# A change to a kernel

A Trainium2 kernel in raw Bass. Each change is traced through the code before it is run; then its result is given, and at the end why.

## The inputs

From the reference program:

~~~python
D_MODEL = 1024
BATCH = 1
SEQ = 256
DEPTH = 1
A_HEADS = 8
A_HEAD_DIM = 128
IDX_HEADS = 8
IDX_DIM = 64
TOPK_MAX = 256
Q_BLOCK = 128
REL_BUCKETS = 32
REL_MAX_DIST = 128
B_HEADS = 8
B_HEAD_DIM = D_MODEL // B_HEADS
B_CHUNK = 64
C_HEADS = 4
C_QK_DIM = 256
C_V_DIM = 512
C_CHUNK = 128
N_GROUPS = 4
EXPERTS_PER_GROUP = 8
N_EXPERTS = N_GROUPS * EXPERTS_PER_GROUP
EXPERT_TOPK = 2
D_EXPERT = 512
EPS = 1e-6
A_WIDTH = A_HEADS * A_HEAD_DIM
B_WIDTH = B_HEADS * B_HEAD_DIM
C_QK_WIDTH = C_HEADS * C_QK_DIM
C_V_WIDTH = C_HEADS * C_V_DIM
IN_SPLITS = (A_WIDTH, A_WIDTH, A_WIDTH, IDX_HEADS * IDX_DIM, IDX_DIM, IDX_HEADS,
             B_WIDTH, B_WIDTH, B_WIDTH, B_WIDTH,
             C_QK_WIDTH, C_QK_WIDTH, C_V_WIDTH, C_V_WIDTH,
             D_MODEL, D_MODEL, D_MODEL)
N_IN = sum(IN_SPLITS)
DEPTH_2 = 2
N_A = DEPTH_2 // 2
N_B = DEPTH_2 - N_A
D_FF = ((8 * D_MODEL // 3 + 127) // 128) * 128
FFN_RES_SCALE = 0.5
D_A = 2 * D_MODEL
CHUNK = 128
SGU_GROUPS = 8
def setup_inputs(seed=0):
    out = dict(first_inputs(seed))
    for name, value in second_inputs(seed + 1).items():
        if name != "x":
            out[name + "_2"] = value
    return out
def setup_inputs(seed=0):
    import zlib
    import numpy as np
    out = dict(_drawn_inputs(seed))
    spreads = {}
    factors = {'norm2_g': 2.765,
     'hgrn_norm_g': 4.145,
     'router_group_b': 64.0,
     'router_expert_b': 8.0,
     'ffn_norm_2': 3.866,
     'mix_norm_2': 3.916,
     'a_ln_g_2': 33.074,
     'a_ln_b_2': 32.238,
     'a_b_s_2': 4.81,
     'kv_norm_2': 20.349,
     'final_norm_2': 8.328}
    for name, (base, spread) in spreads.items():
        noise = np.random.default_rng([zlib.crc32(name.encode()), seed]).standard_normal(out[name].shape)
        drawn = base * np.exp(spread * noise) if base else spread * noise
        out[name] = jnp.asarray(drawn.astype(out[name].dtype))
    for name, factor in factors.items():
        out[name] = (out[name] * factor).astype(out[name].dtype)
    return out
~~~

## The kernel

This version passes the check below. Parts that the changes do not touch are left out, as marked.

~~~python
from contextlib import ExitStack
import numpy as np
import concourse.bass as bass
from concourse import mybir
F32 = mybir.dt.float32
F32R = mybir.dt.float32r
U32 = mybir.dt.uint32
I32 = mybir.dt.int32
ALU = mybir.AluOpType
ACT = mybir.ActivationFunctionType
AX = mybir.AxisListType.X
NR = 5
NH = 4
NQ = 8
# ... lines 15 to 22 left out
C_ID, C_ONE, C_J, C_SU, C_SL, C_UI, C_IOTA, C_CM = range(0, 1024, 128)
# ... lines 24 to 28 left out
C_QM, C_RANK = 0, 4
# ... lines 30 to 41 left out
    def wait_ge(self, *key):
        if key not in self.at:
            assert self.dry, key
            return
        s, v = self.at[key]
        if self.past.get(id(s), 0) < v:
            self.past[id(s)] = v
            self.e.wait_ge(s.sem, v)
# ... lines 50 to 65 left out
    def __init__(self, n, slot, prev, dst, src, release=None):
        self.n, self.slot, self.prev, self.dst, self.src, self.release = n, slot, prev, dst, src, release
        self.succ, self.final, self.raw, self.after = None, None, None, None
# ... lines 69 to 75 left out
        self.end, self.name, self.kind = info.get("end", False), info.get("name"), info.get("kind")
        self.width = info.get("width", 512)
        self.after = None
# ... lines 79 to 86 left out
def rv(ap):
    return ap.bitcast(F32R)
def v256(ap):
    return ap.rearrange("p (c n) -> p c n", n=256)
def build(nc, a, out, scr):
    with ExitStack() as ctx:
        base = (nc.sbuf_base + 31) // 32 * 32
        placed = [0]
        def mem(off, n):
            placed[0] += 1
            return nc.alloc_sbuf_tensor_at(f"m{placed[0]}", [128, n], F32, offset=base + 4 * off)[:, :]
        def hl(offh, offl, n):
            return rv(v256(mem(offh, n))), rv(v256(mem(offl, n)))
        bank = [ctx.enter_context(nc.psum_tensor(f"bank{i}", [128, 512], F32)) for i in range(8)]
        signals, at, prefix = {}, {}, [""]
        def then_inc(ins, name, *keys, by=1):
            name = prefix[0] + name
            if name not in signals:
                signals[name] = Signal(ctx.enter_context(nc.semaphore(name)))
            s = signals[name]
            s.n += by
            for k in keys:
                at[k] = (s, s.n)
            ins.then_inc(s.sem, by)
        slots = {("raw", i): mem(2048 * i, 2048) for i in range(NR)}
# ... lines 112 to 114 left out
        VT = mem(22144, 128)
        V2 = mem(22272, 32)
        x = mem(22304, 2048).rearrange("p (t n) -> p t n", t=2)
        small = mem(24352, 512)
        KX = mem(53120, 36)
        for i, o in enumerate((31264, 24864, 45600, 48688)):
            slots["ex", i] = mem(o, 2048)
# ... lines 122 to 133 stand in the diff
            slots["half", i] = mem(1024 * i, 1024)
        ex_first = [("ex", i) for i in (9, 10, 0, 1, 2, 3, 4)]
        ex_raw, ex_split = [("raw", i) for i in range(5)], [("ex", i) for i in (5, 7, 6, 8)]
        def K(c, n=128):
            return KC[:, c:c + n]
# ... lines 139 to 147 left out
        def load(dst, src, slot=None, release=None):
            if slot is None:
                kind, n = "raw", NR
                c = counts.get(kind, 0)
                counts[kind] = c + 1
                slot = (kind, c % n)
# ... lines 154 to 158 left out
        def plan_gemm1(name, W, kc, col0, ncols, width=512):
            G[name] = []
            per = 2048 // width
# ... lines 162 to 172 left out
        def plan_gemm2(name, W, kc, cols, evenodd=False):
            G[name] = []
            for g, c in enumerate(cols):
                for k0 in range(0, kc, 8):
                    ld = load(lambda r: r[:, 0:2048].rearrange("p (k n) -> p k n", n=256),
                              W[k0 * 128:(k0 + 8) * 128, c:c + 256].rearrange("(k p) n -> p k n", p=128))
                    for b in range(2):
                        v = ld.raw.rearrange("p (k n) -> p k n", n=256)
# ... lines 181 to 183 left out
        def plan_ada(g, q, slot=None):
            ld = load(lambda r: r.rearrange("p (k n) -> p k n", n=512),
                      a["ada_w"][0][q * 512:(q + 1) * 512, g * 512:(g + 1) * 512].rearrange("(k p) n -> p k n", p=128), slot)
            G["ada", g, q] = [Piece(plan, ld, ld.raw.rearrange("p (k n) -> p k n", n=512), 2048, ada=(g, q))]
        def plan_branch(name, gcol, W, kc, adas):
            for i in range(4):
                plan_gemm2(f"{name}g{i}", win, 8, [gcol + 256 * i])
                plan_gemm2(f"{name}w{i}", W, kc, [256 * i])
                plan_ada(*adas[i])
        def expert_src(e, s):
# ... lines 194 to 201 stand in the diff
                                       for j in range(4)]
            assert not order
        def plan_overflow():
            for e in range(32):
                for s in range(6):
                    OL[e, s] = load(lambda r: r, expert_src(e, s), ("over", s % 2), ("ovu", e, s))
# ... lines 208 to 255 left out
        ld = load(lambda r: r[:, 0:576].rearrange("p (k n) -> p k n", n=72),
                  win[:, IK:IK + 72].rearrange("(k p) n -> p k n", p=128))
# ... lines 258 to 317 left out
        vp, colp, g2p = tiny(24), tiny(16), tiny(8)
# ... lines 319 to 348 left out
        gs = {"A": mem(37152, 512), "B": mem(44064, 512), "C": mem(43552, 512)}
        obT = hl(24864, 31264, 2048)
        cgs = mem(35872, 512)
        ocT = hl(35360, 39456, 4096)
# ... lines 353 to 356 left out
        rj = mem(36896, 512)
        rF = [v256(mem(o, 1024)) for o in (35360, 44576)]
        rC = mem(51424, 128)
        xs = mem(26912, 2048).rearrange("p (t n) -> p t n", t=2)
# ... lines 361 to 378 stand in the diff
        fgain = tiny(8)
        class Norm:
            def __init__(self, name, gain, src, ready, oT=35360, row=None):
                self.name, self.gain, self.src, self.ready = name, gain, src, ready
                self.sq, self.ss, self.half = tiny(4), tiny(2), tiny(2)
                both = mem(oT, 4096)
                self.T = rv(v256(both[:, 0:2048])), rv(v256(both[:, 2048:4096]))
                self.both = rv(both.rearrange("p (h c n) -> p c h n", h=2, c=8))
# ... lines 387 to 454 left out
        where_is = {}
        def tensor(e, w):
# ... lines 457 to 469 left out
            def full(ins, *key):
                then_inc(ins, f"full{where_is[key]}", ("full", key))
            def quads(o, s, m, first=True, last=True):
                for i in range(0, 128, 32):
                    ins = e.matmul(o[i:i + 32], s[:, i:i + 32], m, start=first, stop=last, skip_group_check=True)
                return ins
# ... lines 476 to 524 left out
            def gemm2_wide(name, N):
                for p in walk(name):
                    w.wait_ge(*skey(p, "L"))
                    b = take("m", name, p.b)
                    for k in range(8):
                        w.wait_ge(N.name, k // 2)
                        H, L = parts(p, 128 * k, 128)
# ... lines 532 to 589 left out
            def first():
                o = {}
                for n, p in enumerate(walk("first")):
                    keys = [(p.name, g) for g in groups(p)]
                    w.wait_ge(*skey(p, "L"))
                    if p.k == 0:
                        for j, key in enumerate(keys):
                            o[key] = take(4 + j if n == 2 else "m", *key)
                    step = 256 * len(keys)
                    for j, key in enumerate(keys):
                        if j and n in (1, 4, 7):
                            shift_rows(1, n // 3 + 1)
                        for b in range(2):
                            for i in range(p.m):
                                k = p.k + i
                                w.wait_ge(*h_ready(k))
                                ins = three(o[key][:, 256 * b:256 * b + 256], parts(p, step * i + 256 * j + 128 * b, 128),
                                            (hT[0][:, k, :], hT[1][:, k, :]), k == 0 and b == 0, k == 7, True)
                    used(ins, p, *(keys if p.end else []))
                    if n in (0, 3, 6):
                        shift_rows(0, n // 3 + 1)
                    if n in (1, 4, 7):
                        shift_columns(n // 3 + 1)
# ... lines 613 to 726 left out
            def retention():
                for h in range(4):
                    A = cA[:, 384 * (h % 2):384 * (h % 2) + 384]
                    def part(z, p, lo, hi):
# ... lines 731 to 759 left out
            def slow_turn(name, src, key, chunks):
                w.wait_ge(*key)
                for c in range(0, chunks, 2):
                    turn_pair((name, c // 2), src, c)
                    yield
                yield
            def warm(n, b=None):
                for _ in range(n):
                    e.matmul(bank[where_is["wo", 0, 1] if b is None else b][:, 0:128], K(C_ID), K(C_ONE), start=True, stop=True)
# ... lines 769 to 786 stand in the diff
                w.wait_ge("rWs")
                b = take("s", "rbias")
                for c in range(8):
                    ins = quads(b[:, 0:36], K(C_ONE), rWs[:, c, :], c == 0, c == 7)
                full(ins, "rbias")
            def x_turn(g, ts=(0, 1)):
                for t in ts:
                    w.wait_ge("x1", t, g)
                    b = take("s", "r", g, t)
                    for c in range(4):
                        o = 512 * g + 128 * c
                        ins = e.transpose(b[:, 128 * c:128 * c + 128], x[:, t, o:o + 128], K(C_ID))
# ... lines 799 to 851 left out
            def route():
                w.wait_ge("SEL")
                b = take(3, "rank")
                quads(b[:, 0:32], rC, GW[:, 0, 0:32])
                quads(b[:, 32:64], rC, GW[:, 1, 0:32], last=False)
                full(quads(b[:, 32:64], K(C_ONE), GW[:, 0, 0:32], first=False), "rank")
                b = take(2, "sum")
# ... lines 859 to 886 stand in the diff
                for i in range(2):
                    c = 2 * (s - 4) + i
                    w.wait_ge("taken", ("et", q))
                    for n in range(2):
                        for j, ld in enumerate(XL["set", q, s]):
                            w.wait_ge(*(("ld", ld.n, i) if (q, s) == (NQ - 1, 5) else ("ld", ld.n)))
                            ins = e.matmul(b[n][32 * j:32 * j + 32, :], eT[q % 2][:, 128 * c + 32 * j:128 * c + 32 * j + 32],
                                           ld.raw[:, 1024 * i + 512 * n:1024 * i + 512 * n + 512], start=c == 0, stop=c == 3,
                                           skip_group_check=True)
                    if (q, s, i) == (NQ - 1, 5, 0):
                        warm(8, 4)
                then_inc(ins, "ex_used", ("exu", q, s), ("full", ("ed", q)))
            def y_turn():
                for cp in range(4):
                    b = take("m", "f0", cp)
                    for i in range(4):
                        c, t = 2 * cp + i // 2, i % 2
                        w.wait_ge("y", NQ - 2, t, c // 4)
                        e.matmul(b[:, 128 * i:128 * i + 128], y[t][:, 128 * c:128 * c + 128], K(C_ID), start=i == 0, stop=False,
                                 skip_group_check=True)
            def y_last(n):
                w.wait_ge("finf", NQ - 1, n)
                for c in range(4 * n, 4 * n + 4):
                    ins = e.matmul(bank[where_is["f0", c // 2]][:, 256 * (c % 2):256 * (c % 2) + 256],
                                   (sg if n else hgx)[:, 128 * (c % 4):128 * (c % 4) + 128], ST(NQ - 1).bitcast(F32),
# ... lines 912 to 914 left out
            def experts():
                for q in range(NQ):
                    if q == NQ - 1:
                        held = dict(holder)
                        when(e, w, overflow)
                        holder.clear()
                        holder.update(held)
                    b = take(q % 2, "eu", q, 0)
# ... lines 923 to 928 stand in the diff
                    if q == 0:
                        slot_gates()
                    up(q, 3, b)
                    w.wait_ge("hg", q)
                    b = take(5, "et", q)
                    for c in range(4):
                        ins = e.transpose(b[:, 128 * c:128 * c + 128], hgx[:, c:512:4], K(C_ID))
                    full(ins, "et", q)
                    if q == NQ - 1:
# ... lines 938 to 958 left out
            def overflow():
# ... lines 960 to 967 left out
                for ex in range(32):
                    for kind in range(2):
                        b = [take(2 * kind + t, "og", ex, kind, t) for t in range(2)]
                        for h in range(2):
                            ld = OL[ex, 2 * kind + h]
                            w.wait_ge("ld", ld.n)
                            for i in range(4):
                                k = 4 * h + i
                                w.wait_ge("taken", ("oX", k))
# ... lines 977 to 979 left out
                            then_inc(ins, "used", ("ovu", ex, 2 * kind + h), *[("full", ("og", ex, kind, t)) for t in range(2)])
# ... lines 981 to 999 left out
            def enter(N, part):
                for t in range(2):
                    w.wait_ge(*N.ready[part][t])
# ... lines 1003 to 1014 left out
            def ffn(n, then=None):
# ... lines 1016 to 1046 left out
                def first():
                    held = {z: list(walk(f"f{n}{z}0")) for z in "gu"}
                    o = {}
                    for part in range(2):
                        for z in "gu":
                            for p in held[z]:
                                w.wait_ge(*skey(p, "L"))
                                if part == 0 and p.b == 0:
                                    o[z] = take((4 if z == "g" else 6) if n else "m", p.name, 0)
                                for k in range(4 * part, 4 * part + 4):
                                    w.wait_ge(N.name, k // 2)
                                    ins = three(o[z][:, 256 * p.b:256 * p.b + 256], parts(p, 128 * k, 128),
                                                (N.T[0][:, k, :], N.T[1][:, k, :]), k == 0 and p.b == 0, k == 7, True)
                                if part:
                                    used(ins, p, *([(p.name, 0)] if p.b else []))
                            if part == 0 and z == "g" and n:
                                enter(N, 1)
                            if part == 0 and z == "u" and n == 0:
                                scatter(NQ - 1)
                    if n:
                        row(N, 5)
# ... lines 1068 to 1099 left out
            def stick_logits(j):
# ... lines 1101 to 1104 left out
                def block(h, u):
                    r = slice(64 * (h % 2), 64 * (h % 2) + 64)
                    c = 256 * ((4 * j + h) // 2) + (0, 128, 128)[u]
                    k_ = kk[r, 256 * j + 128 * (u // 2):256 * j + 128 * (u // 2) + 128]
                    n = 3 * PLACE[h] + u
                    return e.matmul(b[n // 4][:, 128 * (n % 4):128 * (n % 4) + 128], k_, qq[r, c:c + 128], start=True,
                                    stop=True, skip_group_check=True)
                block(2, 1)
                then_inc(block(2, 2), "stick", ("szm", j))
# ... lines 1114 to 1289 left out
        def scalar(e, w):
            ticks = Ticks()
            split = [0]
            def inc(ins, what, *keys):
                then_inc(ins, "act_" + what, *keys)
            def taken(ins, *key, also=()):
                then_inc(ins, f"bank{where_is[key]}_act", ("taken", key), *also)
# ... lines 1297 to 1360 left out
            def turned_high(name, T, cp, gain=None):
# ... lines 1362 to 1365 left out
                else:
                    for q in range(2):
                        inc(e.activation(T[0][:, 2 * cp + q, :], b[:, 256 * q:256 * q + 256], ACT.Copy,
                                         scale=gain(2 * cp + q)), "turn", (name + "H", cp))
# ... lines 1370 to 1509 left out
            def x_scaled():
                w.wait_ge(*skey(G["wo"][-1], "used"))
                for i in range(2):
                    w.wait_ge("rrec")
                    inc(e.activation(xs[:, i, :].rearrange("p (k c) -> p k c", k=8), x[:, i, :].rearrange("p (c k) -> p k c", k=8), ACT.Copy,
                                     scale=ssr[:, i:i + 1]), "xs", ("xs", i))
            def gather(g):
                q0, q1 = parts_of[g]
                n = 128 * (q1 - q0)
                per = 1 if g else 2
                for k in range(8):
                    if k // per % 2 == 0:
# ... lines 1522 to 1528 stand in the diff
                        inc(ins, "xg", ("XG", g, k))
            def hidden_high(q):
                for n in range(2):
                    w.wait_ge("full", ("ed", q))
# ... lines 1533 to 1536 left out
            def experts():
                for q in range(NQ):
                    if q == NQ - 1:
# ... lines 1540 to 1545 left out
                    if q > 1:
                        w.wait_ge("exu", q - 2, 5)
# ... lines 1548 to 1671 left out
            def stick():
# ... lines 1673 to 1690 left out
                for step in range(16):
                    if step == 0:
                        w.wait_ge("kk2")
                        for i in range(2):
                            then_inc(e.dma_start(kk_of[1 - i][i], kk_of[i][i]), "dup_in", ("kkd",), by=16)
# ... lines 1696 to 1719 left out
            then_inc(e.dma_start(KC[:, 0:256], a["consts"][:, 0:256]), "id_in", ("ident",), by=16)
            o = 0
            for ap, n in ((a["ada_b"][0], 48), (a["norm1_g"][0], 8)):
                then_inc(e.dma_start(vv0[o:o + n, :], ap.rearrange("(r n) -> r n", n=128)), "rows_in0", ("rows", 0), by=16)
# ... lines 1724 to 1728 left out
            for ap, n in ((a["norm2_g"][0], 8), (a["ffn_norm_2"].rearrange("a b n -> (a b n)"), 32),
                          (a["mix_norm_2"].rearrange("a n -> (a n)"), 16), (a["kv_norm_2"], 8), (a["hgrn_lb_raw"][0], 8)):
                then_inc(e.dma_start(vv0[o:o + n, :], ap.rearrange("(r n) -> r n", n=128)), "rows_in1", by=16)
                o += n
            then_inc(e.dma_start(vv3[0:8, :], a["a_b_s_2"][0]), "rows_in1", by=16)
            then_inc(e.dma_start(vv3[8:9, :], a["hgrn_norm_g"]), "rows_in1", by=16)
            then_inc(e.dma_start(vv3[9:17, :], a["final_norm_g"].rearrange("(r n) -> r n", n=128)), "rows_in1", ("rows", 1),
                     by=16)
# ... lines 1737 to 1755 left out
            first = [p.j for p in G["first"]]
# ... lines 1757 to 1780 left out
            for p in walk("ik"):
# ... lines 1782 to 1785 left out
                then_inc(e.dma_start(ik[64:128], ik[0:64]), "dup_in", ("ik2",), by=16)
# ... lines 1787 to 1909 left out
            then_inc(e.dma_start(out[0, 128:256, 0:512], y[1][:, 0:512]), "out1", ("out_done", 1), by=16)
        acc_free = {7: ("full", ("ada", 6)), 9: ("full", ("ada", 8)), 5: ("full", ("ada", 4)), 11: ("full", ("ada", 10)),
                    6: ("oaL", 1), 8: ("full", ("co", 3, 1)), 10: ("bs", "B", 3)}
        def vector(e, w):
# ... lines 1914 to 1916 left out
            def inc(ins, what, *keys):
                then_inc(ins, "dve_" + what, *keys)
            def taken(ins, *key, also=()):
                then_inc(ins, f"bank{where_is[key]}_dve", ("taken", key), *also)
# ... lines 1921 to 1965 left out
            def run_ada(g, q):
                for p in walk(("ada", g, q)):
# ... lines 1968 to 1970 left out
                    kind, half = g // 2, g % 2
# ... lines 1972 to 1983 left out
                    else:
                        o = (gt1 if kind == 2 else gt2)[:, 512 * half:512 * half + 512]
                        w.wait_ge("gt_b", kind)
# ... lines 1987 to 1999 left out
            def turned_low(name, T, cp, gain=None):
                b = got(name, cp)
                w.wait_ge(name + "H", cp)
                if gain is None:
                    H, L = [z.rearrange("p c n -> p (c n)")[:, 512 * cp:512 * cp + 512] for z in T]
# ... lines 2005 to 2012 left out
            def split_low(name, T, src):
                for i in range(2):
                    w.wait_ge(name + "H", i)
                    H, L = [z.rearrange("p c n -> p (c n)")[:, 1024 * i:1024 * i + 1024] for z in T]
# ... lines 2017 to 2163 left out
            def branch(name):
                for i in range(4):
# ... lines 2166 to 2187 left out
                    if name == "C" and i == 2:
                        b = got("rbias")
                        taken(e.tensor_tensor(rt["bias"], b[:, 0:36], rB, ALU.add), "rbias")
            def mg_low(j):
                w.wait_ge("mgH", j)
                o = slice(512 * j, 512 * j + 512)
                H, L = [z.rearrange("p c n -> p (c n)")[:, o] for z in mgT]
# ... lines 2195 to 2207 stand in the diff
                per = 1 if g else 2
                for k in range(8):
                    if k // per % 2:
# ... lines 2211 to 2217 stand in the diff
                        inc(ins, "xg", ("XG", g, k))
            def router_weights():
                w.wait_ge("cols", 9)
                then(e.scalar_tensor_tensor(out=g2, in0=cols[:, 24:32], scalar=1.0, in1=VT[:, 56:64], op0=ALU.add,
                                            op1=ALU.mult))
                w.wait_ge("colp", 9)
                inc(e.scalar_tensor_tensor(out=g2p, in0=colp[:, 8:16], scalar=1.0, in1=vp[:, 16:24], op0=ALU.add,
                                           op1=ALU.mult), "router", ("g2p",))
                w.wait_ge("router")
                inc(e.tensor_tensor(rWs, rW, cols[:, 16:24].unsqueeze(2).to_broadcast([128, 8, 36]), ALU.mult), "router",
                    ("rWs",))
                inc(e.tensor_tensor(rWg, rW, g2.unsqueeze(2).to_broadcast([128, 8, 36]), ALU.mult), "router", ("rWg",))
# ... lines 2230 to 2233 left out
            def route():
# ... lines 2235 to 2237 left out
                inc(e.tensor_reduce(ssr, s2, AX, ALU.add), "route", ("rss",))
# ... lines 2239 to 2273 left out
                SEL, GT = [GW[:, :, o:o + 32].rearrange("p t (g e) -> p t g e", g=4) for o in (0, 32)]
                hot = Gh.unsqueeze(3).to_broadcast([128, 2, 4, 8])
                w.wait_ge("Gh")
                for t in range(2):
                    ins = e.scalar_tensor_tensor(out=SEL[:, t], in0=R["rep"][:, t, :].unsqueeze(1).to_broadcast([128, 4, 8]),
                                                 scalar=-2e38, in1=Gh[:, t, :].unsqueeze(2).to_broadcast([128, 4, 8]),
                                                 op0=ALU.is_le, op1=ALU.mult)
                inc(ins, "route", ("SEL",))
                inc(e.tensor_tensor(R["g1"], gl, bc(R["m"], 4), ALU.subtract), "route", ("gexp0",))
                inc(e.tensor_tensor(R["d"], R["ing"], bc(R["m8"][:, :, 0:1].rearrange("p t n -> p (t n)"), 8), ALU.subtract),
                    "route", ("d0",))
                inc(e.tensor_scalar(R["sel"], R["rep"], -2e38, None, ALU.is_le), "route", ("sel",))
# ... lines 2286 to 2293 stand in the diff
                w.wait_ge("cm")
                taken(e.tensor_scalar(R["fl"], R["cm"], 32.5, None, ALU.is_gt), "sum")
                w.wait_ge("taken", ("sum",))
                inc(e.tensor_copy(flag.bitcast(I32), R["fl"]), "route", ("gi",))
# ... lines 2298 to 2300 left out
                w.wait_ge("sel")
                then(e.tensor_tensor(R["E"], R["E"], R["sel"], ALU.mult))
                then(e.tensor_reduce(R["den"], R["E"], AX, ALU.add))
                then(e.tensor_tensor(R["den"], R["den"], R["gs"], ALU.mult))
# ... lines 2305 to 2310 stand in the diff
                                      KX[:, C_QM:C_QM + 4].unsqueeze(1).to_broadcast([128, 8, 4]), ALU.mult), "gw")
                w.wait_ge("taken", ("gw",))
                inc(e.tensor_reduce(gw, R["gm"],
                                    AX, ALU.add), "route", ("gw",))
            def experts():
                w.wait_ge("gt", 11)
                for q in range(NQ):
                    if q == NQ - 1:
# ... lines 2319 to 2354 left out
            def overflow():
                for i in range(2):
                    inc(e.tensor_scalar(oD[:, 128 * i:128 * i + 128], K(C_ID), ssr[:, i:i + 1], None, ALU.mult), "over",
                        ("oD", i))
# ... lines 2359 to 2373 left out
                for t in range(2):
                    for n in range(2):
# ... lines 2376 to 2378 left out
                        w.wait_ge("y", NQ - 3, t, n)
# ... lines 2380 to 2429 left out
            def ffn(n, then_=None, keep=False, enters=None):
# ... lines 2431 to 2458 left out
                def ev_up(c):
# ... lines 2460 to 2472 left out
                    H, L = [z.rearrange("p c n -> p (c n)") for z in fb[2 * (c % 2):2 * (c % 2) + 2]]
# ... lines 2474 to 2563 left out
            def stick():
# ... lines 2565 to 2585 left out
                def out_low(j):
                    b = got("sbo", j)
                    w.wait_ge("osH", j)
                    H, L = [z.rearrange("p c n -> p (c n)")[:, 512 * j:512 * j + 512] for z in osT]
# ... lines 2590 to 2611 left out
            first = [p.j for p in G["first"]]
            def gains(c4):
                b = got("shc", c4)
                o = slice(2 * c4, 2 * c4 + 2)
                both, bias = [z[:, 0:16].rearrange("p (s c) -> p s c", s=2)[:, :, o] for z in (cols, VT)]
# ... lines 2617 to 2630 left out
            def h_low(cp):
                w.wait_ge("hG", cp)
                w.wait_ge("hH", cp)
                H, L = [z.rearrange("p c n -> p (c n)")[:, 512 * cp:512 * cp + 512] for z in hT]
# ... lines 2635 to 2654 left out
            raw = VT[:, 120:128]
# ... lines 2656 to 2727 left out
            def f0_entered(N, part):
# ... lines 2729 to 2732 left out
                for t in range(2):
                    w.wait_ge("y", NQ - 1, t, 1)
# ... lines 2735 to 2804 left out
        def gpsimd(e, w):
            ticks = Ticks()
            def inc(ins, what, *keys):
                then_inc(ins, "pool_" + what, *keys)
# ... lines 2809 to 2880 left out
            def branch(name):
                for i in range(4):
                    def ev_out(p):
# ... lines 2884 to 2886 left out
                        w.wait_ge(*(("mg", "A", 3) if name == "B" else ("mg", "B", 3, 0)))
# ... lines 2888 to 2910 left out
            branch("B")
            branch("C")
            when(e, w, lambda: w.wait_ge("ov_y"))
        def sync(e, w):
            split = [0]
            fetched = set()
            def fetch(ld):
                if ld.prev:
                    w.wait_ge(*(ld.prev.release or skey(ld.prev.final, "L")))
# ... lines 2920 to 2926 stand in the diff
                    q = plan[split[0]]
                    split[0] += 1
                    if q.load.final is q and q.load.succ and q.load.succ.n not in fetched:
                        fetch(q.load.succ)
# ... lines 2931 to 2934 left out
            def first(kind, n):
                return next(ld for ld in loads if ld.slot == (kind, n))
            def branch(name):
                for i in range(4):
                    run(f"{name}g{i}")
                    if name == "C" and i == 3:
# ... lines 2941 to 2945 left out
                        fetch(first("pre", 1))
# ... lines 2947 to 2949 left out
                    if g in (4, 10) and q:
                        kind = g // 2
                        if kind == 2:
                            w.wait_ge(*skey(G["Aw3"][-1], "used"))
                        else:
                            w.wait_ge("full", ("ocT", 7))
                        then_inc(e.dma_start(gt1 if kind == 2 else gt2, a["ada_b"][0][kind * 1024:(kind + 1) * 1024]
# ... lines 2957 to 2966 stand in the diff
                            w.wait_ge("taken", ("cd", 3))
                            fetch(first("ex", 4))
            def router_in():
                for dst, src in ((rW[:, :, 0:4], a["router_group_w"][0].rearrange("(k p) n -> p k n", p=128)),
                                 (rW[:, :, 4:36], a["router_expert_w"][0].rearrange("(k p) n -> p k n", p=128)),
                                 (rB[:, 0:4], a["router_group_b"][0].partition_broadcast(128)),
                                 (rB[:, 4:36], a["router_expert_b"][0].partition_broadcast(128))):
                    then_inc(e.dma_start(dst, src), "router_in", ("router",), by=16)
            def overflow():
                w.wait_ge("exu", NQ - 2, 3)
                for ex in range(32):
                    for s in range(6):
                        fetch(OL[ex, s])
                w.wait_ge("ov_y")
            then_inc(e.dma_start(vv2[0:8, :], a["c"][0].rearrange("(r n) -> r n", n=128)), "c_in", ("c",), by=16)
            then_inc(e.dma_start(x, a["x"][0].rearrange("(t p) n -> p t n", p=128)), "x_in", ("x",), by=16)
            for ld in first_loads:
                fetch(ld)
            then_inc(e.dma_start(KC[:, 256:], a["consts"][:, 256:C_N]), "consts_in", by=16)
            then_inc(e.dma_start(KX, a["consts"][:, C_N:]), "consts_in", ("consts",), by=16)
            for i, src in enumerate((a["ada_b"][0][3072:4096], a["ada_b"][0][4096:5120], a["norm2_g"][0])):
                then_inc(e.dma_start(vp[:, 8 * i:8 * i + 8], src.rearrange("(p k) -> p k", k=8)), "vp_in", ("vp",), by=16)
            run("first")
            w.wait_ge("full", ("shc", 3))
            then_inc(e.dma_start(aB[0:32, :], a["rel_bias"]), "rel_in", by=16)
            then_inc(e.dma_start(aO[0:32, :], a["buckets"]), "rel_in", ("rel_bias",), by=16)
            run("bi", "iq", "ik", "aq")
            w.wait_ge("aU")
            then_inc(e.dma_start(scr.ap().rearrange("(h n) -> h n", h=8), aU[0:8, :]), "scr_out", ("scr",), by=16)
# ... lines 2996 to 3001 left out
            then_inc(e.dma_start(aM.rearrange("p (h n) -> p h n", h=8), skew), "skew_in", ("aM",), by=16)
# ... lines 3003 to 3006 left out
            branch("B")
# ... lines 3008 to 3010 left out
            for i in (0, 2):
                fetch(first("pre", i))
            run("wo")
            for pair in (G["wo"][-4:-2], G["wo"][-2:]):
                i = (pair[0].slot + 1) % NH // 2
                assert [(p.slot + 1) % NH for p in pair] == [2 * i, 2 * i + 1]
                w.wait_ge(*skey(pair[1], "used"))
# ... lines 3018 to 3023 stand in the diff
                        when(e, w, overflow)
                    if (q, s) == (NQ - 1, 5):
                        for ld in XL["set", q, s]:
                            w.wait_ge(*ld.prev.release)
                        for i in range(2):
                            for ld in XL["set", q, s]:
                                o = slice(1024 * i, 1024 * i + 1024)
                                then_inc(e.dma_start(ld.raw[:, o], ld.src[:, o]), f"ld_{'last' if i else ''}{ld.slot[0]}{ld.slot[1]}",
                                         ("ld", ld.n, i), by=16)
                        continue
                    for ld in XL["set", q, s]:
                        if ld.n not in fetched:
                            fetch(ld)
# ... lines 3037 to 3039 left out
            w.wait_ge("exu", NQ - 1, 3)
            then_inc(e.dma_start(fg[0], a["final_norm_g"].partition_broadcast(128)), "fg_in0", ("fg", "xf"), by=16)
            for c in range(12):
# ... lines 3043 to 3046 left out
                if c == 4:
# ... lines 3048 to 3050 left out
                    then_inc(e.dma_start(lng, a["a_ln_g_2"][0].partition_broadcast(128)), "ln_in", by=16)
                    then_inc(e.dma_start(lnb, a["a_ln_b_2"][0].partition_broadcast(128)), "ln_in", ("ln_in",), by=16)
# ... lines 3053 to 3061 left out
            then_inc(e.dma_start(fg[1], a["final_norm_2"].partition_broadcast(128)), "fg_in1", ("fg", "out"), by=16)
# ... lines 3063 to 3068 left out
            then_inc(e.dma_start(out[0, 0:128, :], y[0]), "out0", ("out_done", 0), by=16)
            w.wait_ge("out", 1)
            then_inc(e.dma_start(out[0, 128:256, 512:1024], y[1][:, 512:1024]), "out2", ("out_done", 2), by=16)
# ... lines 3072 to 3078 left out
        block = ctx.enter_context(nc.Block())
# ... lines 3080 to 3128 left out
~~~

## The check

Each version is built for the chip and then run in the instruction-level simulator with its race detector on. The run must end, and the outputs must be finite and agree with the reference within bounds. A version can fail by a data race, a semaphore race, a deadlock, NaN or inf, wrong values, a read of memory that it has not written, or a refusal by the build. The simulator fills memory that was never written with NaN and refuses most reads of bytes that still belong to an earlier tile.

## Change 1, to the kernel above

~~~diff
--- before.py
+++ after.py
@@ -122,12 +122,13 @@
         for i in range(2):
             slots["ex", 9 + i] = mem(53184 + 2048 * i, 2048)
         for i in range(2):
-            slots["over", i] = mem((26912, 35360)[i], 2048)
+            slots["over", i] = mem((26912, 36384)[i], 2048)
         slots["ex", 4] = mem(18432 + C_LV, 2048)
         for i in range(4):
             slots["ex", 5 + i] = mem(10240 + 2048 * i, 2048)
-        for i, o in enumerate((37408, 39456, 41504, 43552, 28960)):
+        for i, o in enumerate((37408, 39456, 41504, 43552, 28960, 35360)):
             slots["pre", i] = mem(o, 2048)
+        slots["pre", 6] = [mem(o, 1024) for o in (34336, 47664)]
         for i in range(8):
             slots["ada", i] = mem(35360 + 2048 * i, 2048)
         for i in range(10):
@@ -194,8 +195,10 @@
             W = a[("expert_w_gate", "expert_w_up", "expert_w_down")[s // 2]][0, e]
             return W.rearrange("(p h k) n -> p h (k n)", p=128, h=2)[:, s % 2, :]
         def plan_experts():
-            order = ex_first + [("pre", i) for i in (4, 1, 0, 2)] + ex_raw[:4] + [("pre", 3)] + ex_raw[4:] + ex_split
-            order += (ex_first + ex_raw + ex_split) * 9 + ex_first + ex_raw + ex_split[:3] + ex_raw + ex_first
+            pre = [("pre", i) for i in range(7)]
+            order = ex_first[:6] + pre[5:7] + ex_first[6:] + [pre[4], pre[1], pre[0], pre[2]] + ex_raw[:2] + pre[3:4]
+            order += ex_raw[2:] + ex_split + (ex_first + ex_raw + ex_split) * 9
+            order += ex_raw + ex_first + ex_split[:1] + ex_raw + ex_first
             for q in range(NQ):
                 for s in range(6):
                     XL["set", q, s] = [load(lambda r: r, expert_src(4 * q + j, s), order.pop(0), ("exu", q, s))
@@ -361,18 +364,25 @@
         Z = mem(51064, 360)
         GW = mem(51760, 128).rearrange("p (t n) -> p t n", t=2)
         rk = mem(51888, 64)
-        Sx = mem(33312, 2048).rearrange("p (t n) -> p t n", t=2)
+        S0 = mem(31008, 256).rearrange("p (q t n) -> p q t n", q=1, t=2)
+        S1 = mem(35360, 768).rearrange("p (q t n) -> p q t n", q=3, t=2)
+        S4 = mem(34336, 1024).rearrange("p (q t n) -> p q t n", q=4, t=2)
+        X0 = mem(33312, 1024).rearrange("p (q k n) -> p q k n", q=1, k=8)
+        Xr = mem(36384, 7168).rearrange("p (q k n) -> p q k n", q=NQ - 1, k=8)
+        def Sx(q0, q1):
+            return S4[:, q0 - 4:q1 - 4] if q0 >= 4 else S1[:, q0 - 1:q1 - 1] if q0 else S0
+        def XG(q0, q1):
+            return Xr[:, q0 - 1:q1 - 1] if q0 else X0
         def ST(q):
-            return rv(Sx[:, :, 128 * q:128 * q + 128])
-        XG = mem(35360, 8192).rearrange("p (q k n) -> p q k n", q=NQ, k=8)
+            return rv(Sx(q, q + 1)[:, 0])
         parts_of = [(0, 1), (1, 4), (4, 8)]
         part_with = [0, 1, 1, 1, 2, 2, 2, 2]
         sg, hgx = mem(21504, 512), mem(44064, 512)
         eT = [mem(44576, 512), mem(45088, 512)]
         y = [mem(47664, 1024), mem(50736, 1024)]
         fin = [rv(mem(28960 + 512 * i, 512)) for i in range(4)]
-        oX = v256(mem(37408, 2048))
-        osg, ohg, oT = [[mem(39456 + 1024 * i + 512 * t, 512) for t in range(2)] for i in range(3)]
+        oX = v256(mem(38432, 2048))
+        osg, ohg, oT = [[mem(o + 512 * t, 512) for t in range(2)] for o in (40480, 41504, 33312)]
         oD, oG, of = mem(21504, 256), mem(21760, 64), osg[0]
         fg = [mem(42528, 1024), mem(43552, 1024)]
         nD, fj = mem(19456, 256), mem(19712, 1024)
@@ -769,18 +779,18 @@
             def fill(lo, hi):
                 for j in range(lo, hi):
                     e.matmul(bank[4 + j // 4][:, 128 * (j % 4):128 * (j % 4) + 128], K(C_ID), K(C_ONE), start=True, stop=True)
-            def gather(g, banks):
+            def gather(g, banks, ks=range(8)):
                 q0, q1 = parts_of[g]
                 n = 128 * (q1 - q0)
                 per = 1 if g else 2
-                for k in range(8):
+                for k in ks:
                     if k % per == 0:
                         o = take(banks[k // per % len(banks)], "ga", g, k // per)
                     for i in range(2):
                         w.wait_ge("xs", i)
                         w.wait_ge("Sx", g, i)
-                        ins = e.matmul(o[:, k % per * n:k % per * n + n], xs[:, i, 128 * k:128 * k + 128], Sx[:, i, 128 * q0:128 * q1],
-                                       start=i == 0, stop=i == 1)
+                        ins = e.matmul(o[:, k % per * n:k % per * n + n].rearrange("p (q n) -> p q n", n=128),
+                                       xs[:, i, 128 * k:128 * k + 128], Sx(q0, q1)[:, :, i, :], start=i == 0, stop=i == 1)
                     if k % per == per - 1:
                         full(ins, "ga", g, k // per)
             def router_bias():
@@ -859,28 +869,33 @@
                 quads(b[:, 0:32], K(C_ONE), GW[:, 0, 0:32], last=False)
                 full(quads(b[:, 0:32], K(C_ONE), GW[:, 1, 0:32], first=False), "sum")
                 warm(3)
-                gather(0, (4, 5, 6, 7))
+                gather(0, (4, 5, 6, 7), range(4))
             def slot_gates():
                 w.wait_ge("GT")
+                for g in (1, 2):
+                    w.wait_ge("Sx", g, 1)
                 b = take(1, "gw")
                 for q in range(NQ):
                     for i in range(2):
-                        ins = quads(b[:, 4 * q:4 * q + 4], Sx[:, i, 128 * q:128 * q + 128], GW[:, i, 32 + 4 * q:36 + 4 * q],
+                        ins = quads(b[:, 4 * q:4 * q + 4], Sx(q, q + 1)[:, 0, i, :], GW[:, i, 32 + 4 * q:36 + 4 * q],
                                     i == 0, i == 1)
                 full(ins, "gw")
             def slots_turned(q0, q1):
                 for q in range(q0, q1):
                     b = take(4 + q % 2, "ST", q)
                     for i in range(2):
-                        ins = e.transpose(b[:, 128 * i:128 * i + 128], Sx[:, i, 128 * q:128 * q + 128], K(C_ID))
+                        ins = e.transpose(b[:, 128 * i:128 * i + 128], Sx(q, q + 1)[:, 0, i, :], K(C_ID))
                     full(ins, "ST", q)
+            def block(ld, i):
+                part, o = (ld.raw[i // 2], 512 * (i % 2)) if ld.slot == ("pre", 6) else (ld.raw, 512 * i)
+                return part[:, o:o + 512]
             def up(q, s, b):
                 for i in range(4):
                     k = 4 * (s % 2) + i
                     w.wait_ge("XG", part_with[q], k)
                     for j, ld in enumerate(XL["set", q, s]):
                         w.wait_ge("ld", ld.n)
-                        ins = e.matmul(b[32 * j:32 * j + 32, :], XG[:, q, k, 32 * j:32 * j + 32], ld.raw[:, 512 * i:512 * i + 512],
+                        ins = e.matmul(b[32 * j:32 * j + 32, :], XG(q, q + 1)[:, 0, k, 32 * j:32 * j + 32], block(ld, i),
                                        start=k == 0, stop=k == 7, skip_group_check=True)
                 then_inc(ins, "ex_used", ("exu", q, s), ("full", ("eu", q, s // 2)))
             def down(q, s, b):
@@ -923,6 +938,8 @@
                     up(q, 0, b)
                     if q:
                         scatter(q - 1)
+                    else:
+                        gather(0, (4, 5, 6, 7), range(4, 8))
                     up(q, 1, b)
                     b = take(2 + q % 2, "eu", q, 1)
                     up(q, 2, b)
@@ -1522,7 +1539,7 @@
                         continue
                     b = got("ga", g, k // per)
                     z = b[:, k % per * n:k % per * n + n].rearrange("p (q n) -> p q n", n=128)
-                    ins = e.activation(XG[:, q0:q1, k, :], z, ACT.Identity, scale=g2p[:, k:k + 1], bias=colp[:, k:k + 1])
+                    ins = e.activation(XG(q0, q1)[:, :, k, :], z, ACT.Identity, scale=g2p[:, k:k + 1], bias=colp[:, k:k + 1])
                     if k % per == per - 1:
                         taken(ins, "ga", g, k // per, also=[("XG", g, k)])
                     else:
@@ -2195,13 +2212,13 @@
                 inc(e.tensor_tensor(L, mg[:, o], H.bitcast(F32), ALU.subtract), "split", ("mgL", j))
             def slots_of(g):
                 q0, q1 = parts_of[g]
-                n = 4 * (q1 - q0)
-                b = bank[where_is["rank",]]
+                v = rk if g else bank[where_is["rank",]]
                 for t in range(2):
-                    o = rv(Sx[:, t, 128 * q0:128 * q1]).rearrange("p (e r) -> p e r", r=32)
-                    v = b[:, 32 * t + 4 * q0:32 * t + 4 * q1].unsqueeze(2).to_broadcast([128, n, 32])
-                    inc(e.tensor_tensor(o, KX[:, C_RANK:C_RANK + 32].unsqueeze(1).to_broadcast([128, n, 32]), v, ALU.is_equal),
-                        "route", ("Sx", g, t))
+                    o = rv(Sx(q0, q1)[:, :, t, :]).rearrange("p q (e r) -> p q e r", r=32)
+                    ranks = KX[:, C_RANK:C_RANK + 32].unsqueeze(1).unsqueeze(1).to_broadcast([128, q1 - q0, 4, 32])
+                    of_token = v[:, 32 * t + 4 * q0:32 * t + 4 * q1].rearrange("p (q e) -> p q e", e=4).unsqueeze(3)
+                    inc(e.tensor_tensor(o, ranks, of_token.to_broadcast([128, q1 - q0, 4, 32]), ALU.is_equal), "route",
+                        ("Sx", g, t))
             def gather(g):
                 q0, q1 = parts_of[g]
                 n = 128 * (q1 - q0)
@@ -2211,7 +2228,7 @@
                         continue
                     b = got("ga", g, k // per)
                     z = b[:, k % per * n:k % per * n + n].rearrange("p (q n) -> p q n", n=128)
-                    ins = e.tensor_scalar(XG[:, q0:q1, k, :], z, g2p[:, k:k + 1], colp[:, k:k + 1], ALU.mult, ALU.add)
+                    ins = e.tensor_scalar(XG(q0, q1)[:, :, k, :], z, g2p[:, k:k + 1], colp[:, k:k + 1], ALU.mult, ALU.add)
                     if k % per == per - 1:
                         taken(ins, "ga", g, k // per, also=[("XG", g, k)])
                     else:
@@ -2286,8 +2303,6 @@
                 got("rank")
                 slots_of(0)
                 gather(0)
-                slots_of(1)
-                slots_of(2)
                 taken(e.tensor_copy(rk, bank[where_is["rank",]][:, 0:64]), "rank", also=[("rk",)])
                 b = got("sum")
                 inc(e.tensor_reduce(R["cm"], b[:, 0:32], AX, ALU.max), "route", ("cm",))
@@ -2305,6 +2320,10 @@
                 then(e.reciprocal(R["den"], R["den"]))
                 then(e.tensor_tensor(R["wg"], R["E"], bc(R["den"], 8), ALU.mult))
                 inc(e.tensor_tensor(GT, hot, R["wg"].unsqueeze(2).to_broadcast([128, 2, 4, 8]), ALU.mult), "route", ("GT",))
+                w.wait_ge("exu", 0, 1)
+                w.wait_ge("rk")
+                slots_of(1)
+                slots_of(2)
                 b = got("gw")
                 taken(e.tensor_tensor(R["gm"],
                                       b[:, 0:32].rearrange("p (q j) -> p q j", j=4),
@@ -2920,7 +2939,11 @@
                 kind, i = ld.slot
                 if kind == "half" and i % 2 == 0:
                     kind, i = "raw", i // 2
-                then_inc(e.dma_start(ld.dst(ld.raw), ld.src), f"ld_{kind}{i}", ("ld", ld.n), by=16)
+                if ld.slot == ("pre", 6):
+                    for h in range(2):
+                        then_inc(e.dma_start(ld.raw[h], ld.src[:, 1024 * h:1024 * h + 1024]), "ld_pre6", ("ld", ld.n), by=16)
+                else:
+                    then_inc(e.dma_start(ld.dst(ld.raw), ld.src), f"ld_{kind}{i}", ("ld", ld.n), by=16)
                 fetched.add(ld.n)
             def ahead(p):
                 while split[0] < reach(p):
@@ -2957,10 +2980,11 @@
                                              .partition_broadcast(128)), f"gt_in{kind}", ("gt_b", kind), by=16)
                     if name == "B" and i < 2:
                         fetch(first("ex", 9 + i))
+                    if name == "B" and i == 1:
+                        w.wait_ge("full", ("ocT", 7))
+                        router_in()
                     if name == "C":
                         w.wait_ge("full", ("ocT", 7))
-                        if i == 0:
-                            router_in()
                         w.wait_ge(*skey(G["Bw3"][-1], "used"))
                         fetch(first("ex", i))
                         if i == 0:
@@ -3018,6 +3042,8 @@
                 for kind in (5 + i, 7 + i):
                     fetch(first("ex", kind))
             w.wait_ge("full", ("lg", 1))
+            for i in (5, 6, 3):
+                fetch(first("pre", i))
             for q in range(NQ):
                 for s in range(6):
                     if (q, s) == (NQ - 1, 3):
~~~

### Trace

1. Hunks in order.
 - Slots: `over 1` moves to 36384; new `pre 5` at 35360; new `pre 6` is a list of two halves, 34336 and 47664.
 - `plan_experts`: new slot order.
 - `Sx` splits into S0 (31008), S1 (35360), S4 (34336). `XG` splits into X0 (33312) and Xr (36384). `oX`, `osg`, `ohg`, `oT` move.
 - Tensor: `gather` gains `ks`, and its second half moves into `experts`; `slot_gates` gains waits; `block` picks a half.
 - Scalar and vector: `XG(q0, q1)`; `slots_of` becomes 4-D and reads `rk`; `slots_of(1)` and `slots_of(2)` move after GT.
 - Sync: two DMAs for `pre 6`, `router_in` moves to branch B, three early fetches after `lg`.

2. Order length. 6+2+1+4+2+1+3+4 = 23, then 16·9 = 144 gives 167, then 5+7+1+5+7 = 25 gives 192. The need is 8·6·4 = 192, so `assert not order` holds.
 Set (0,0) is ex 9, 10, 0, 1; (0,1) is ex 2, ex 3, pre 5, pre 6; (0,2) is ex 4, pre 4, pre 1, pre 0; (0,3) is pre 2, raw 0, raw 1, pre 3.

3. Does the new tail make sync wait on q=7 before it reaches `when(e, w, overflow)` at (7,3)? Entries 168..179 fill (7,0) to (7,2): raw 1..4, ex 9, 10, 0, 1, ex 2, 3, 4, 5. Their predecessors are entries 159..162, 151..157 and 163, all of q=6. Thus sync enters the overflow branch without a q=7 release. After it, raw 0 needs (6,5) and raw 1..3 need (7,0), which tensor issues after its own overflow. The last set is ex 1, 2, 3, 4, whose predecessors lie in (7,1) and (7,2). No cycle.

4. `pre 6` is a list. Its only user is (0,1), j=3. `block` returns half `i // 2`, columns `512 * (i % 2)`, so i=0..3 covers both halves. `down` indexes `ld.raw` directly but runs only for s≥4. `fetch` bypasses `ld.dst`. Both DMAs raise `ld_pre6` and set `("ld", ld.n)`; the second leaves the key at 32, so the waiter sees both transfers complete. The Trainium skill (DMA page) warns about partial counts when DMAs share a semaphore; only the full total is awaited here.

5. Intervals. pre 5 is 35360–37408 and covers S1 (35360–36128) and the head of Xr (36384 onward). pre 6 covers S4 (34336–35360) and y[0] (47664–48688). Can S1 or S4 be written while weights are still read? Vector runs `w.wait_ge("exu", 0, 1)` before `slots_of(1)` and `slots_of(2)`, and `exu 0 1` is raised by the last matmul of `up(0, 1)`. Matmuls complete in program order, so both slots are drained.
 Xr ends at 36384+7168 = 43552, exactly where pre 3 starts. Its q=2..7 part overlays pre 0, 1, 2, read in (0,2) and (0,3). The gather of part 1 is issued in a left-out line; Xr was already laid over pre 0..2 by the old XG.
 y[0] is first added to by a scatter that follows q=0's down, well after (0,1).

6. Does moving half of `gather(0)` block anything? Before the loop, k=0..3 fill banks 4 and 5. `up(0,0)` needs XG k=0..3: scalar evacuates k=0,1 and vector k=2,3. Then k=4..7 fill banks 6 and 7, and `up(0,1)` follows. Vector stays in its `gather(0)` at k=6 until tensor has passed `up(0,0)`, which besides XG k=0..3 waits on loads ex 9, 10, 0, 1, fetched early. Afterwards vector copies `rk` and frees "rank" and "sum"; tensor's `take(2 ...)` for `("eu", 0, 1)` comes after `up(0,1)` and depends only on "sum" being freed. Vector reaches its `exu 0 1` wait later. Acyclic.

7. `slot_gates` now waits for `("Sx", 1, 1)` and `("Sx", 2, 1)`. Vector produces them after GT and `exu 0 1`, both possible before `up(0,3)`; vector's `got("gw")` comes after. The t=0 writes precede t=1 on the vector queue under the same semaphore, so the later count covers both. The wait on `rk` precedes reading it, since `("rk",)` is an `also` key of the copy.

8. Operands. `slots_of` output is [128, nq, 4, 32] with three free dims; `KX` is broadcast to the same shape and the rank values are [128, nq, 4, 1] broadcast. The printed `GT` tensor_tensor already has three free dims. For part 2 the moving operand is [128, 4, 128] = 512 columns into one bank, within the one-bank limit. `ST(q)` gives [128, 2, 128], as `y_last` uses. In `slots_of(0)` only one input is in PSUM; KX is in SBUF.

9. Overflow buffers: over 1 is 36384–38432 (XG q=1,2), oX 38432–40480 (q=3,4), osg 40480 (q=5), ohg 41504 (q=6), oT 33312 (X0). XG q=7 sits at 42528–43552, untouched. S1 and S4 are avoided, and ups of q≤6 precede; sync waits `exu 6 3`. fg[0] at 42528 waits `exu 7 3`. The first FFN's T (35360–39456) leaves ST(7) at 35104–35360 alone; S1 users are finished by then, since `y_turn` waits y of NQ-2.

10. Early fetches after `full lg 1`. pre 5 overlays rF[0] (35360–36384) and `rj` (36896–37408); pre 3 overlays rF[1] (44576–45600). rF appears to feed the logits, whose completion is awaited. Is the last write of `rj` before `lg`? Its writer is left out, so this cannot be closed on the lines shown. The earlier occupants of 31008–31264 and 47664–48688 are also left out.

11. `router_in` moves to B, i=1, under `("full", ("ocT", 7))`, the same key as before. Could ocT 7 need B weights that sync has not fetched? `slow_turn` yields between chunks, but the lines that drive it are left out. The same engine waited this key only in C or for gt2. The possibility of a hang stays open without a printed line establishing it; likewise rW's former occupants.

12. Weighing: everything that is printed closes. The riskiest new access is the S1/S4 write over pre 5 and pre 6, closed by `w.wait_ge("exu", 0, 1)`. Residual risks are rj under pre 5 (race) and the earlier ocT wait (hang), neither shown by code. The forecast is that the version should pass.

Verdict before the run: it passes the check (chance of passing: 69 in 100).

### Result

The version passed the check. It also gave the right result on a Trainium2 chip.

## Why change 1 passed

A near version failed with a data race:

~~~text
RaceCondition: Single-core race (core 0)
WRITE(m171_219) without proper synchronization with prior op READ(m145_193) which is PE instruction #5512, but this WRITE is only synchronized with PE instructions through #5509.
Prior Instruction I-10082 :  PE Matmult out=[dt.float32@bank0_set:[[512, 128], [1, 256]]] in=[dt.float32@m145_193_set+1536:[[1792, 128], [1, 256]], dt.float32@m148_196_set+256:[[512, 128], [1, 128]]] start_tensor_calc=False stop_tensor_calc=True tile_size=(128, 128) tile_position=(0, 0) 
[cut]
~~~

From that version to this one:

~~~diff
--- before.py
+++ after.py
@@ -366,9 +366,10 @@
         rk = mem(51888, 64)
         S0 = mem(31008, 256).rearrange("p (q t n) -> p q t n", q=1, t=2)
-        Sr = mem(34336, 1792).rearrange("p (q t n) -> p q t n", q=NQ - 1, t=2)
+        S1 = mem(35360, 768).rearrange("p (q t n) -> p q t n", q=3, t=2)
+        S4 = mem(34336, 1024).rearrange("p (q t n) -> p q t n", q=4, t=2)
         X0 = mem(33312, 1024).rearrange("p (q k n) -> p q k n", q=1, k=8)
         Xr = mem(36384, 7168).rearrange("p (q k n) -> p q k n", q=NQ - 1, k=8)
         def Sx(q0, q1):
-            return Sr[:, q0 - 1:q1 - 1] if q0 else S0
+            return S4[:, q0 - 4:q1 - 4] if q0 >= 4 else S1[:, q0 - 1:q1 - 1] if q0 else S0
         def XG(q0, q1):
             return Xr[:, q0 - 1:q1 - 1] if q0 else X0
~~~

The place where the layout could most easily have broken is the slot matrix of the last group, `ST(NQ - 1)`. `y_last` reads it on the tensor engine while the next phase starts writing its operand. That operand is `both = mem(oT, 4096)` with `oT=35360`, words 35360 to 39456.

In the near version `Sr = mem(34336, 1792)` puts q=7 at 34336 + 1536 = 35872 to 36128, inside those words. The message shows this read: offset 1536 with row 1792 and 256 columns. Counting `mem` calls from `Sr` as m145 makes m148 `sg`, so the read is `y_last(1)` at c=6. The same count makes m171 likely the first `both` of `Norm`. The write was ordered only through PE instruction #5509, while the read is #5512.

`S4 = mem(34336, 1024)` now holds q=4..7, and q=7 is 34336 + 768 = 35104 to 35360, ending where `both` begins. `S1` at 35360 holds only q=1..3, whose reads precede `y_last` on the in-order tensor queue.

The rule comes from the code's addresses and the message: a write by another engine to reused words needs a wait or a barrier that covers their last reader. Here disjoint words remove the need.

The trace in hindsight. The forecast was right. Step 9 decided it: T "leaves ST(7) at 35104–35360 alone", which recounts exactly and is what separates this version from the near one. It was treated briefly, and step 12 named another access as riskiest.

Step 6 is false in "scalar evacuates k=0,1 and vector k=2,3": `if k // per % 2 == 0:` skips on scalar and `if k // per % 2:` skips on vector, so vector takes k=0,1,4,5 and scalar k=2,3,6,7. Hence "at k=6" is also false; vector's last pair is k=4,5. The order it argues still closes.

Steps 10 and 11 rested on left-out lines. The simulator pass settles their doubts there: no race over `rj` was reported, and the earlier `ocT` wait did not hang.

To carry over. When a buffer is split or moved into words that a later phase reuses, compute the address of its last-read slice and compare it with the first later writer's interval. If they overlap, find the wait that covers that very last read.
